# A change to a kernel

A Trainium2 kernel in raw Bass for eight cores. Each change is traced through the code before it is run; then its result is given, and at the end why.

## The inputs

From the reference program:

~~~python
D_MODEL = 2048
BATCH = 8
SEQ = 2048
DEPTH = 1
HEAD_DIM = 64
BLOCK = 128
SWA_WINDOW = 128
SWA_Q_HEADS = (D_MODEL // 2) // HEAD_DIM
SWA_KV_HEADS = max(1, SWA_Q_HEADS // 8)
SWA_GROUP = SWA_Q_HEADS // SWA_KV_HEADS
DIFF_V_DIM = 2 * HEAD_DIM
DIFF_HEADS = (D_MODEL // 2) // DIFF_V_DIM
D_FF = -(-(8 * D_MODEL) // (3 * 256)) * 256
PLE_DIM = 256
EPS = 1e-6
W_SWA_Q = SWA_Q_HEADS * HEAD_DIM
W_SWA_KV = SWA_KV_HEADS * HEAD_DIM
W_DIFF_QK = DIFF_HEADS * 2 * HEAD_DIM
W_DIFF_V = DIFF_HEADS * DIFF_V_DIM
IN_WIDTH = W_SWA_Q + 2 * W_SWA_KV + 2 * W_DIFF_QK + W_DIFF_V
SPLITS = tuple(int(c) for c in np.cumsum([W_SWA_Q, W_SWA_KV, W_SWA_KV, W_DIFF_QK, W_DIFF_QK]))
MIX_WIDTH = W_SWA_Q + W_DIFF_V
kernel_name = "hybrid_swa_sink_diff_attn_block"
def setup_inputs(seed: int = 0) -> dict:
    key = jax.random.key(seed)
    ks = jax.random.split(key, 24)
    f32 = jnp.float32
    def w(k, shape, fan_in):
        return jax.random.normal(k, shape, f32) * (fan_in ** -0.5)
    def gain(k, shape):
        return 1.0 + 0.01 * jax.random.normal(k, shape, f32)
    return {
        "x": jax.random.normal(ks[0], (BATCH, SEQ, D_MODEL), f32),
        "p": jax.random.normal(ks[1], (DEPTH, BATCH, SEQ, PLE_DIM), f32),
        "g_attn": gain(ks[2], (DEPTH, D_MODEL)),
        "w_in": w(ks[3], (DEPTH, D_MODEL, IN_WIDTH), D_MODEL),
        "qn_swa": gain(ks[4], (DEPTH, HEAD_DIM)),
        "kn_swa": gain(ks[5], (DEPTH, HEAD_DIM)),
        "sinks": jax.random.normal(ks[6], (DEPTH, SWA_Q_HEADS), f32),
        "qn_diff": gain(ks[7], (DEPTH, HEAD_DIM)),
        "kn_diff": gain(ks[8], (DEPTH, HEAD_DIM)),
        "lambda_q1": 0.1 * jax.random.normal(ks[9], (DEPTH, HEAD_DIM), f32),
        "lambda_k1": 0.1 * jax.random.normal(ks[10], (DEPTH, HEAD_DIM), f32),
        "lambda_q2": 0.1 * jax.random.normal(ks[11], (DEPTH, HEAD_DIM), f32),
        "lambda_k2": 0.1 * jax.random.normal(ks[12], (DEPTH, HEAD_DIM), f32),
        "g_sub": gain(ks[13], (DEPTH, DIFF_V_DIM)),
        "w_out": w(ks[14], (DEPTH, MIX_WIDTH, D_MODEL), MIX_WIDTH),
        "g_ffn": gain(ks[15], (DEPTH, D_MODEL)),
        "w_gate": w(ks[16], (DEPTH, D_MODEL, D_FF), D_MODEL),
        "w_up": w(ks[17], (DEPTH, D_MODEL, D_FF), D_MODEL),
        "w_down": w(ks[18], (DEPTH, D_FF, D_MODEL), D_FF),
        "g_ple": gain(ks[19], (DEPTH, D_MODEL)),
        "w_ple_gate": w(ks[20], (DEPTH, D_MODEL, D_MODEL), D_MODEL),
        "w_ple_proj": w(ks[21], (DEPTH, PLE_DIM, D_MODEL), PLE_DIM),
        "g_ple_out": gain(ks[22], (DEPTH, D_MODEL)),
    }
~~~

## The kernel

This version passes the check below. Parts that the changes do not touch are left out, as marked.

~~~python
import numpy as np
from contextlib import ExitStack
import concourse.bass as bass
import concourse.mybir as mybir
from concourse.bass_utils import run_bass_kernel_spmd
F32 = mybir.dt.float32
BF16 = mybir.dt.bfloat16
ALU = mybir.AluOpType
AF = mybir.ActivationFunctionType
AX = mybir.AxisListType
S = 2048
D = 2048
HT = S // 2
DFF = 5632
NF = DFF // 128
EPS = 1e-6
NEG = -30000.0
C_GATTN, C_GFFN, C_GPLE, C_GPO = 0, 16, 32, 48
C_QNS, C_KNS, C_QND, C_KND, C_GSUB = 64, 65, 66, 67, 68
C_SINK = 69
C_LQ1, C_LK1, C_LQ2, C_LK2 = 77, 141, 205, 269
C_SROW = 333
C_GSROW = 349
NCST = 480
class Once:
    def __init__(self, eng):
        self.eng = eng
        self.seen = {}
    def wait_ge(self, sem, v):
        if v > self.seen.get(sem.name, 0):
            self.eng.wait_ge(sem, v)
            self.seen[sem.name] = v
class Plan:
    def __init__(self):
        self.steps = []
        self.qk = []
        self.vc = []
        self.clk = 0.0
        self.soon = []
        self.busy = False
        self.ring = 0
        self.fil = []
        self.credit = 0.0
        self.nbank = 0
        self.banks = [7, 3, 4, 5, 6]
        self.nsc = 0
        self.nev = 0
        self.ntp = 0
        self.nod = 0
        self.build()
    def step(self, *s):
        self.steps.append(s)
    def spend(self, ns):
        self.clk += ns
        self.settle()
    def settle(self, force=False):
        if self.busy:
            return
        self.busy = True
        while self.soon:
            i = min(range(len(self.soon)), key=lambda a: self.soon[a][0])
            if self.soon[i][0] > self.clk and not force:
                break
            self.soon.pop(i)[1]()
        self.busy = False
    def later(self, ns, fn):
        self.soon.append((self.clk + ns, fn))
    def rbank(self):
        b = self.ring % 3
        self.ring += 1
        return b
    def pbank(self):
        b = self.banks[self.nbank % len(self.banks)]
        self.nbank += 1
        return b
    def fill(self, ns):
        self.credit += ns
        while self.fil and self.credit > 0:
            t0 = self.clk
            c, fn = self.fil.pop(0)
            fn()
            self.spend(c)
            self.credit -= self.clk - t0
    def fill_all(self):
        self.credit = 0.0
        while self.fil:
            c, fn = self.fil.pop(0)
            fn()
            self.spend(c)
    def fill_cost(self):
        return sum(c for c, _ in self.fil) * 1.1
    def qk_chunk(self, wi, c0, tc, dst):
        me = {}
        wait_ss = 4300
        def mm(k):
            if k == 0:
                me['ch'] = len(self.qk)
                self.qk.append((wi, c0, tc, self.pbank(), dst))
            self.step('mm', me['ch'], k)
            if k == 15:
                self.step('square', me['ch'])
                self.later(800, split)
        def split():
            self.step('split', me['ch'])
            self.later(wait_ss, ss)
        def ss():
            self.step('ss', me['ch'], self.rbank())
            self.clk += 432
            self.later(900, lambda: self.step('fin', me['ch']))
        return [(216, lambda k=k: mm(k)) for k in range(16)]
    def v_chunk(self, wi, c0, ncol, tb0, dst):
        me = {}
        nt = 512 // ncol
        def mm(i, k):
            if i == 0 and k == 0:
                me['vc'] = len(self.vc)
                self.vc.append((wi, c0, ncol, tb0, self.pbank(), dst))
            self.step('vm', me['vc'], i, k)
            if i == nt - 1 and k == 15:
                self.step('vout', me['vc'])
        return [(ncol * 0.43, lambda i=i, k=k: mm(i, k)) for i in range(nt) for k in range(16)]
    def wload(self, wi):
        return [(0, lambda: self.step('wload', wi))] if wi < 17 else []
    def head_qk(self, h, wi):
        out = []
        for tc in range(4):
            out += self.qk_chunk(wi, 0, tc, ('dq', h))
            out += self.qk_chunk(wi, 128, tc, ('dk', h))
        return out + self.wload(wi + 3)
    def pair_v(self, pr, wi, half):
        out = []
        for j in range(half * 4, half * 4 + 4):
            out += self.v_chunk(wi, 0, 256, j * 2, ('dv', pr, j))
        return out + (self.wload(wi + 3) if half == 1 else [])
    def head_zero(self, s, then):
        for i in range(4):
            self.later(300 + 4500 * i, lambda i=i: self.step('zero', s, i))
        self.later(300 + 4500 * 4, then)
    def build(self):
        for pc in range(4):
            self.step('stat', 0, pc)
            if pc == 0:
                self.step('wload', 0)
        self.step('wload', 1)
        self.step('statfin', 0, self.rbank())
        for k in range(16):
            self.step('norm', 0, k)
        self.step('wload', 2)
        for tc in range(4):
            jobs = [self.qk_chunk(0, 0, tc, ('sk', 0)), self.v_chunk(0, 128, 128, tc * 4, ('sv', tc))]
            for qi in range(4):
                jobs.append(self.qk_chunk(1 + qi // 2, (qi % 2) * 128, tc, ('sq', 0, qi)))
            if tc < 3:
                for pc, dl in enumerate((0, 1500, 5000, 8000)):
                    self.later(dl, lambda pc=pc, tc=tc: self.step('stat', tc + 1, pc))
                self.later(11500, lambda tc=tc: self.step('statfin', tc + 1, self.rbank()))
                for k in range(16):
                    self.later(12500 + 600 * k, lambda k=k, tc=tc: self.step('norm', tc + 1, k))
            if tc == 3:
                self.step('table')
            for ji, jb in enumerate(jobs):
                for c, fn in jb:
                    fn()
                    self.spend(c)
                if tc == 3 and ji in (1, 3, 5):
                    self.step('wload', 3 + ji // 2)
        self.nbank = 0
        self.banks = [3, 4, 5]
        for wi in (3, 4):
            for cc in range(2):
                for tc in range(4):
                    self.fil += self.qk_chunk(wi, cc * 128, tc, ('sq', 1, (wi - 3) * 2 + cc))
            self.fil += self.wload(wi + 3)
        self.local_group(0)
        self.step('ones', 0)
        self.head_zero(0, lambda: self.step('aug', 0))
        self.fil += self.pair_v(0, 5, 0) + self.pair_v(0, 5, 1) + self.head_qk(0, 6)
        self.local_group(1)
        vw = {1: 7, 2: 10, 3: 13}
        qw = [5, 8, 9, 11, 12, 14, 15, 16]
        for h in range(7):
            if h == 0:
                self.head_zero(1, lambda: self.step('aug', 1))
            else:
                self.step('aug', h + 1)
            if h < 6:
                pr = h // 2 + 1
                if h % 2 == 0:
                    self.step('ones', pr)
                self.fil += self.pair_v(pr, vw[pr], h % 2)
            self.fil += self.head_qk(h + 1, qw[h + 1])
            if h == 6:
                self.step('gramload')
            self.diff_head(h)
        self.fil += self.gram()
        self.diff_head(7)
        self.ring = 0
        self.tail = len(self.steps)
        self.rbank = lambda: 6
        self.settle(True)
    def local_group(self, g):
        ratio = self.fill_cost() / (31 * 2 * (216 + 112) + 16 * 240)
        q = []
        def front(n, par, kb):
            i = self.nsc
            self.nsc += 1
            self.step('lscore', i, g, n, par, kb, self.rbank())
            self.spend(216)
            self.fill(ratio * 216)
            return i
        def back(n, par, kb, i):
            self.step('lval', i, g, n, par, kb)
            self.spend(112)
            self.fill(ratio * 112)
            if kb == n:
                self.step('lout', i, g, n, par)
                if par == 1:
                    self.later(1100, lambda: tpose(n))
        def tpose(n):
            self.step('ltp', g, n, self.rbank())
            self.clk += 240
        for n in range(16):
            for par in range(2):
                for kb in ((n - 1, n) if n > 0 else (n,)):
                    q.append((n, par, kb, front(n, par, kb)))
                    if len(q) > 3:
                        back(*q.pop(0))
        while q:
            back(*q.pop(0))
        self.fill_all()
    def diff_head(self, h):
        bnd = 1600.0
        attn = 2 * sum((512 - max(0, j - 4 * c) * 128) * 0.84 for c in range(4) for j in range(4 * c + 4))
        ratio = max(0.0, (self.fill_cost() - 8 * bnd) / attn)
        q = []
        def front(c, m, j):
            n = 512 - max(0, j - 4 * c) * 128
            i = self.nsc
            self.nsc += 1
            self.step('score', i, h, c, m, j, self.rbank())
            self.spend(n * 0.42)
            self.fill(ratio * n * 0.42)
            return i
        def back(c, m, j, i):
            if j == 0:
                self.fill(bnd)
            self.step('val', i, h, c, m, j)
            n = 512 - max(0, j - 4 * c) * 128
            self.spend(n * 0.42)
            self.fill(ratio * n * 0.42)
            if j == 4 * c + 3:
                self.step('out', i, h, c, m)
                if m == 1:
                    self.later(4000, lambda: fin1(c))
        def fin1(c):
            self.step('orstd', h, c)
            self.later(1200, lambda: fin2(c))
        def fin2(c):
            self.step('onorm', h, c)
            self.later(3500, lambda: fin3(c))
        def fin3(c):
            self.step('tp', h, c, self.rbank())
            self.clk += 240
        for c in range(4):
            self.step('hook', h, c)
            for m in range(2):
                for j in range(4 * c + 4):
                    q.append((c, m, j, front(c, m, j)))
                    if len(q) > 3:
                        back(*q.pop(0))
        while q:
            back(*q.pop(0))
        self.fill_all()
    def gram(self):
        out = [(4000, lambda: None)]
        for m in range(2):
            for k in range(16):
                out.append((110, lambda m=m, k=k: self.step('gmm', m, k)))
        out.append((0, lambda: self.step('gout')))
        out.append((1500, lambda: None))
        for tc in range(4):
            for mt in range(2):
                for i in range(4):
                    out.append((216, lambda tc=tc, mt=mt, i=i: self.step('pmm', tc, mt, i)))
                out.append((1500, lambda tc=tc, mt=mt: self.step('pout', tc, mt)))
        return out
def build_nc():
    nc = bass.Bass("TRN2", target_bir_lowering=False)
    dt_in = lambda n, s, d=F32: nc.dram_tensor(n, s, d, kind="ExternalInput").ap()
    xT = dt_in("xT", [D, S])
    pT = dt_in("pT", [256, S])
    w_in = dt_in("w_in", [17, 128, 16, 256])
    w_out = dt_in("w_out", [8, 128, 16, 256])
    w_gate = dt_in("w_gate", [NF // 2, 128, 16, 256])
    w_up = dt_in("w_up", [NF // 2, 128, 16, 256])
    w_down = dt_in("w_down", [16, 128, NF, 128])
    w_pg = dt_in("w_pg", [8, 128, 16, 256])
    w_pp = dt_in("w_pp", [256, D])
    w_ppT = dt_in("w_ppT", [128, 16, 256])
    cstd = dt_in("cst", [128, NCST])
    tb_swa = dt_in("tb_swa", [128, 4096])
    aug = dt_in("aug", [48, S])
    tb_c = dt_in("tb_c", [128, 256])
    outT = nc.dram_tensor("outT", [D, S], F32, kind="ExternalOutput").ap()
    hbuf = nc.dram_tensor("hbuf", [D, S], F32, kind="Internal").ap()
    ybuf = nc.dram_tensor("ybuf", [D, S], BF16, kind="Internal").ap()
    ubuf = nc.dram_tensor("ubuf", [D, HT], BF16, kind="Internal").ap()
    vbuf = nc.dram_tensor("vbuf", [D, HT], BF16, kind="Internal").ap()
    xv = xT.rearrange("(kc p) s -> p kc s", p=128)
    yv = ybuf.rearrange("(kc p) s -> p kc s", p=128)
    ubv = ubuf.rearrange("(kc p) s -> p kc s", p=128)
    vbv = vbuf.rearrange("(kc p) s -> p kc s", p=128)
# ... lines 313 to 318 left out
    QK, VC = plan.qk, plan.vc
    nqk = len(QK)
    ch_of = {(c[4], c[2]): i for i, c in enumerate(QK)}
    vc_of = {c[5]: i for i, c in enumerate(VC)}
    last_of_w = {}
    for st_ in plan.steps:
        if st_[0] == 'mm':
            last_of_w[QK[st_[1]][0]] = ('qk', st_[1])
        if st_[0] == 'vm':
            last_of_w[VC[st_[1]][0]] = ('v', st_[1])
# ... lines 329 to 332 left out
    DVE_CASTS = min(i for i, c in enumerate(QK) if c[0] >= 8)
    ARENA_B = 204 * 1024
    with ExitStack() as st:
        T = lambda name, shape, dt: st.enter_context(nc.sbuf_tensor(name, shape, dt))
        sem = lambda name: st.enter_context(nc.semaphore(name))
# ... lines 338 to 346 left out
        psall = st.enter_context(nc.psum_tensor("psall", [128, 4096], F32))
        ps = [psall[:, i * 512:(i + 1) * 512] for i in range(8)]
        psb = [a.bitcast(BF16) for a in ps]
        def at(kb, shape, dt):
            esz = 2 if dt == BF16 else 4
            n = int(np.prod(shape[1:]))
            off = int(kb * 1024)
            assert off + n * esz <= ARENA_B
            v = arena[:, off // 2:(off + n * esz) // 2]
            if dt != BF16:
                v = v.bitcast(dt)
            if len(shape) == 3:
                v = v.rearrange("p (a b) -> p a b", a=shape[1], b=shape[2])
            return v
        xpc = [at(142 + 8 * i, [128, 4, 512], F32) for i in range(6)]
        uT = at(0, [128, 16, S], BF16)
        wB = [at(64 + 8 * i, [128, 16, 256], BF16) for i in range(3)]
        uq = [at(88 + 16 * i, [128, 4, S], BF16) for i in range(2)]
        kg = [[at(120 + 8 * g + 4 * m, [128, S], BF16) for m in range(2)] for g in range(2)]
        vag = [at(136 + 3 * g, [128, 16, 66], BF16) for g in range(2)]
        tbl = at(152, [128, 8, 512], F32)
        yst = [at(168 + 4 * i, [128, 4, 512], BF16) for i in range(2)]
        ebuf = [at(176 + i, [128, 512], BF16) for i in range(6)]
        ta = [at(182 + 2 * i, [128, 512], F32) for i in range(3)]
        yk = [at(188 + i, [128, 512], BF16) for i in range(2)]
        sqn = [at(190 + 2 * i, [128, 512], F32) for i in range(2)]
        hi = [at(194 + i, [128, 512], BF16) for i in range(2)]
        lo = [at(196 + i, [128, 512], BF16) for i in range(2)]
        rt = [at(198 + 2 * i, [128, 512], F32) for i in range(3)]
        dq = [[at(88 + 16 * s_ + 4 * m, [128, S], BF16) for m in range(2)] for s_ in range(2)]
        dk = [[at(96 + 16 * s_ + 4 * m, [128, S], BF16) for m in range(2)] for s_ in range(2)]
        vd = [at(o, [128, 16, 130], BF16) for o in (142, 147, 120, 125)]
        atb = [at(o, [128, 4, 128], F32) for o in (130, 132)]
        od = [at(o, [128, 4, 128], F32) for o in (134, 168)]
        sqd = at(170, [128, 4, 128], F32)
        ytk = [at(o, [128, 4, 128], BF16) for o in (172, 173)]
        ys = [at(o, [128, 512], BF16) for o in (174, 175, 182)]
        acc_e = at(104, [128, 512], F32)
        acc_o = at(106, [128, 512], F32)
        sqx = [at(108 + 2 * i, [128, 512], F32) for i in range(4)]
        rtx = at(116, [128, 512], F32)
        lam_t = at(118, [128, 128], F32)
        pT_g = at(160, [128, 2, S], BF16)
        wpT = at(152, [128, 16, 256], BF16)
        ghi = at(88, [128, 2, 256], BF16)
        glo = at(89, [128, 2, 256], BF16)
        ptmp = at(184, [128, 512], F32)
        pss = [at(144 + 2 * i, [128, 512], F32) for i in range(4)]
        rstd3 = at(174, [128, S], F32)
        rstd2 = at(182, [128, S], F32)
        sil = [at(163 + 2 * i, [128, 512], F32) for i in range(5)]
        wg = [at(120, [128, 16, 256], BF16), at(136, [128, 16, 256], BF16)]
        wu = [at(128, [128, 16, 256], BF16), at(144, [128, 16, 256], BF16)]
        wd = [at(152 + 11 * i, [128, NF, 128], BF16) for i in range(2)]
        yT = at(0, [128, 16, S], BF16)
        wC = [at(64 + 8 * i, [128, 16, 256], BF16) for i in range(2)]
        ht = [at(80, [128, HT], F32), at(84, [128, HT], F32), at(144, [128, HT], F32)]
        xc = [at(o, [128, HT], F32) for o in (136, 140, 186, 190)]
        sqC = at(148, [128, HT], F32)
        ust = [at(168 + 2 * i, [128, HT], BF16) for i in range(2)]
        rall = at(196, [128, S], F32)
        uF = at(88, [128, 16, HT], BF16)
        u0p = at(0, [128, 16, HT], BF16)
        aT = at(0, [128, NF, HT], BF16)
        h1 = [at(136 + 4 * i, [128, HT], F32) for i in range(3)]
        us = [at(148 + 2 * i, [128, HT], BF16) for i in range(2)]
        sqE = at(190, [128, HT], F32)
        pTb = at(32, [128, 2, S], BF16)
        wpp = at(40, [128, 2, D], BF16)
        h3 = [at(64 + 4 * i, [128, HT], F32) for i in range(5)]
        o3 = [at(o, [128, HT], F32) for o in (84, 136, 140, 144)]
        sg = [at(152 + 2 * i, [128, 512], F32) for i in range(4)]
        tt = [at(160 + 2 * i, [128, 512], F32) for i in range(4)]
        wp = [at(o, [128, 16, 256], BF16) for o in (120, 128, 48, 56)]
        maskb = cb[:, 0:128]
        ident = cb[:, 128:256]
        g_of = {'sk': cst[:, C_KNS:C_KNS + 1], 'sq': drv[:, 0:1], 'dq': drv[:, 1:2], 'dk': cst[:, C_KND:C_KND + 1]}
        gsr = cst[:, C_GSROW:C_GSROW + 128]
        gs_bc = bass.AP(gsr.tensor, gsr.offset, [list(gsr.ap[0]), [0, 4], [1, 128]])
        smc = lambda i: sm[:, i * 4:i * 4 + 4]
        def wide(ap, n):
            return bass.AP(ap.tensor, ap.offset, [list(ap.ap[0]), [1, 4], [0, n]])
        def O_of(h, m):
            b0 = (6, 4)[m] if h == 7 else 6
            return psall[:, b0 * 512:(b0 + 2) * 512].rearrange("p (a b) -> p a b", a=4, b=256), b0
        order = [(nb * 4 + n2, hf) for nb in range(4) for hf in (1, 0) for n2 in range(4)]
        H1C = [6, 5, 5]
        HTC = [11, 11, 10]
        d_cst, d_cb, d_tbl, d_gram = sem("d_cst"), sem("d_cb"), sem("d_tbl"), sem("d_gram")
        d_x, d_wB, d_kd = sems("d_x", 6), sems("d_wB", 3), sems("d_kd", 4)
        d_aug, d_yst, d_ys, d_yT = sems("d_aug", 2), sems("d_yst", 2), sems("d_ys", 3), sems("d_yT", 2)
        d_wC, d_xc, d_ht, d_ust = sems("d_wC", 2), sems("d_xc", 4), sems("d_ht", 3), sems("d_ust", 2)
        d_wg, d_wu, d_wd = sems("d_wg", 2), sems("d_wu", 2), sems("d_wd", 2)
        d_u, d_v, d_h1, d_h1s, d_us = sem("d_u"), sem("d_v"), sems("d_h1_", 3), sems("d_h1s", 3), sems("d_us", 2)
        d_wp, d_pp = sems("d_wp", 4), sem("d_pp")
        d_h3, d_o3 = sems("d_h3", 5), sems("d_o3", 4)
        s_lam, s_lexp, s_setup, s_vones, s_zero = sem("s_lam"), sem("s_lexp"), sem("s_setup"), sem("s_vones"), sem("s_zero")
        s_xsq, s_acce, s_acco, s_stat = sem("s_xsq"), sem("s_acce"), sem("s_acco"), sem("s_stat")
        s_xln, s_rtx, s_norm = sem("s_xln"), sem("s_rtx"), sem("s_norm")
        s_mm, s_sq, s_hia, s_hiv, s_lo = sem("s_mm"), sem("s_sq"), sem("s_hia"), sem("s_hiv"), sem("s_lo")
        s_ss, s_ln, s_rt, s_fin = sem("s_ss"), sem("s_ln"), sem("s_rt"), sem("s_fin")
        s_vm, s_vout = sem("s_vm"), sem("s_vout")
        s_sc, s_add, s_exp, s_mask, s_val = sem("s_sc"), sem("s_add"), sem("s_exp"), sem("s_mask"), sem("s_val")
        s_den, s_rec, s_oev = sem("s_den"), sem("s_rec"), sem("s_oev")
        s_ltp, s_yst = sem("s_ltp"), sem("s_yst")
        s_od, s_odq, s_osum, s_oln, s_ors = sem("s_od"), sem("s_odq"), sem("s_osum"), sem("s_oln"), sem("s_ors")
        s_odn, s_ytk, s_tp, s_ys = sem("s_odn"), sem("s_ytk"), sem("s_tp"), sem("s_ys")
        s_gm, s_ghi, s_glo, s_pm, s_pd, s_pss = sem("s_gm"), sem("s_ghi"), sem("s_glo"), sem("s_pm"), sem("s_pd"), sem("s_pss")
        s_r3m, s_r3l, s_r3 = sem("s_r3m"), sem("s_r3l"), sem("s_r3")
        s_op, s_h, s_u, s_hsq, s_hacc, s_haccv = sem("s_op"), sem("s_h"), sem("s_u"), sem("s_hsq"), sem("s_hacc"), sem("s_haccv")
        s_r1m, s_r1l, s_r1 = sem("s_r1m"), sem("s_r1l"), sem("s_r1")
        s_gate, s_up, s_t1, s_t2, s_sil, s_a = sem("s_gate"), sem("s_up"), sem("s_t1"), sem("s_t2"), sem("s_sil"), sem("s_a")
        s_dn, s_h1, s_v, s_esq, s_eacc, s_eaccv = sem("s_dn"), sem("s_h1"), sem("s_v"), sem("s_esq"), sem("s_eacc"), sem("s_eaccv")
        s_r2m, s_r2l, s_r2 = sem("s_r2m"), sem("s_r2l"), sem("s_r2")
        s_pg, s_pp, s_sgs, s_sig, s_tt, s_tm, s_out = (sem("s_pg"), sem("s_pp"), sem("s_sgs"), sem("s_sig"), sem("s_tt"),
                                                       sem("s_tm"), sem("s_out"))
        def tensor(pe):
            w = Once(pe)
            free = {b: (s_vones, 0) for b in range(8)}
            nst = 0
            nev = 0
            def steps(todo):
                nonlocal nst, nev
                for p in todo:
                    kind = p[0]
                    if kind == 'statfin':
                        tc, b = p[1], p[2]
                        w.wait_ge(*free[b])
                        w.wait_ge(s_setup, 1)
                        w.wait_ge(s_acce, tc * 7 + 7)
                        pe.matmul(ps[b], lhsT=ones_f[:], rhs=acc_e, start=True, stop=False)
                        w.wait_ge(s_acco, tc * 7 + 7)
                        pe.matmul(ps[b], lhsT=ones_f[:], rhs=acc_o, start=False, stop=True).then_inc(s_stat, 1)
                        free[b] = (s_xln, tc + 1)
                    elif kind == 'mm':
                        ch, k = p[1], p[2]
                        wi, c0, tc, b, dst = QK[ch]
                        if k == 0:
                            w.wait_ge(*free[b])
                            w.wait_ge(d_wB[wi % 3], 16 * (wi // 3 + 1))
                        w.wait_ge(s_norm, tc * 16 + k + 1)
                        mm = pe.matmul(ps[b], lhsT=wB[wi % 3][:, k, c0:c0 + 128], rhs=uT[:, k, tc * 512:tc * 512 + 512],
                                       start=k == 0, stop=k == 15)
                        if k == 15:
                            mm.then_inc(s_mm, 1)
                            free[b] = (s_fin, ch + 1)
                    elif kind == 'ss':
                        ch, b = p[1], p[2]
                        w.wait_ge(*free[b])
                        w.wait_ge(s_lo, ch + 1)
                        pe.matmul(ps[b], lhsT=blk_b[:], rhs=hi[ch % 2], start=True, stop=False)
                        pe.matmul(ps[b], lhsT=blk_b[:], rhs=lo[ch % 2], start=False, stop=True).then_inc(s_ss, 1)
                        free[b] = (s_ln, ch + 1)
                    elif kind == 'vm':
                        vc, i, k = p[1], p[2], p[3]
                        wi, c0, ncol, tb0, b, dst = VC[vc]
                        if i == 0 and k == 0:
                            w.wait_ge(*free[b])
                            w.wait_ge(d_wB[wi % 3], 16 * (wi // 3 + 1))
                        t = tb0 + i
                        w.wait_ge(s_norm, (t // 4) * 16 + k + 1)
                        mm = pe.matmul(ps[b][:, i * ncol:(i + 1) * ncol], lhsT=uT[:, k, t * 128:t * 128 + 128],
                                       rhs=wB[wi % 3][:, k, c0:c0 + ncol], start=k == 0, stop=k == 15)
                        if i == 512 // ncol - 1 and k == 15:
                            mm.then_inc(s_vm, 1)
# ... lines 512 to 547 left out
                    elif kind == 'score':
                        i, h, c, m, j, b = p[1:]
                        N = 512 - max(0, j - 4 * c) * 128
# ... lines 551 to 557 left out
                    elif kind == 'val':
# ... lines 559 to 561 left out
                        V = vd[((h // 2) % 2) * 2 + h % 2]
# ... lines 563 to 606 left out
            def oproj(n, pr, k0, k1):
# ... lines 608 to 613 left out
                for k in range(k0, k1):
# ... lines 615 to 619 left out
                    for t in range(2):
                        c0 = (2 * pr + t) * 512
                        mm = pe.matmul(ps[bb[t]], lhsT=wC[n // 2 % 2][:, k, (n % 2) * 128:(n % 2) * 128 + 128],
                                       rhs=yT[:, k, c0:c0 + 512], start=k == 0, stop=k == 15)
                        if k == 15:
                            mm.then_inc(s_op, 1)
# ... lines 626 to 640 left out
            for hf in range(2):
                for f in range(NF):
                    F = hf * NF + f
# ... lines 644 to 725 left out
        def scalar(act):
# ... lines 727 to 730 left out
            def steps(todo):
                for p in todo:
# ... lines 733 to 776 left out
                    elif kind == 'ltp':
# ... lines 778 to 780 left out
                        if n % 4 == 0:
                            w.wait_ge(d_yst[n // 4 % 2], 16 * (g * 2 + n // 8))
                        c0 = (n % 4) * 128
                        act.activation(out=y[:, :, c0:c0 + 128], in_=psb[b][:, 0:512].rearrange("p (a b) -> p a b", a=4, b=128),
                                       func=AF.Copy).then_inc(s_yst, 1)
                    elif kind == 'score':
                        i, h, c, m, j, b = p[1:]
                        N = 512 - max(0, j - 4 * c) * 128
# ... lines 789 to 867 left out
        def vector(dve):
# ... lines 869 to 885 left out
            w.wait_ge(s_setup, 3)
            dve.tensor_scalar(out=drv[:, 3:4], in0=drv[:, 3:4], scalar1=-0.2, scalar2=None, op0=ALU.add, op1=ALU.bypass)
            dve.tensor_scalar(out=gsr, in0=gsr, scalar1=0.8, scalar2=None, op0=ALU.mult, op1=ALU.bypass).then_inc(s_setup, 1)
            w.wait_ge(s_setup, 4)
# ... lines 890 to 896 left out
            def steps(todo):
                nonlocal nev, nrec, nsd
                for p in todo:
                    kind = p[0]
                    if kind == 'stat':
                        tc, pc = p[1:]
                        for k in range(pc * 4, pc * 4 + 4):
                            if k >= 2 and k % 2 == 0:
                                num = tc * 7 + (k - 2) // 2
                                w.wait_ge(s_xsq, tc * 16 + k + 1)
                                w.wait_ge(s_acce, num)
                                dve.tensor_tensor(out=acc_e, in0=acc_e, in1=sqx[(tc * 14 + k - 2) % 4], op=ALU.add).then_inc(s_acce, 1)
                    elif kind == 'norm':
                        tc, k = p[1:]
# ... lines 911 to 915 left out
                    elif kind == 'split' and p[1] >= DVE_CASTS:
# ... lines 917 to 919 left out
                        dve.tensor_copy(out=hi[ch % 2], in_=sqn[ch % 2]).then_inc(s_hiv, 1)
                    elif kind == 'fin':
                        ch = p[1]
                        wi, c0, tc, b, dst = QK[ch]
                        t0, t1 = tc * 512, tc * 512 + 512
                        gc = g_of[dst[0]]
                        w.wait_ge(s_rt, ch + 1)
                        if dst[0] == 'sq':
                            dve.scalar_tensor_tensor(out=uq[dst[1]][:, dst[2], t0:t1], in0=ps[b], scalar=gc, in1=rt[ch % 3],
                                                     op0=ALU.mult, op1=ALU.mult).then_inc(s_fin, 1)
                        else:
                            if dst[0] == 'sk':
                                lo_t, hi_t = kg[0][0], kg[1][1]
                            else:
                                w.wait_ge(s_zero, 1 + 4 * (dst[1] % 2 + 1))
                                lo_t, hi_t = (dq if dst[0] == 'dq' else dk)[dst[1] % 2]
                            dve.scalar_tensor_tensor(out=lo_t[0:64, t0:t1], in0=ps[b][0:64, :], scalar=gc[0:64, :],
                                                     in1=rt[ch % 3][0:64, :], op0=ALU.mult, op1=ALU.mult)
                            dve.scalar_tensor_tensor(out=hi_t[64:128, t0:t1], in0=ps[b][64:128, :], scalar=gc[64:128, :],
                                                     in1=rt[ch % 3][64:128, :], op0=ALU.mult, op1=ALU.mult).then_inc(s_fin, 1)
                    elif kind == 'vout':
                        vc = p[1]
                        wi, c0, ncol, tb0, b, dst = VC[vc]
                        nt = 512 // ncol
                        src = ps[b].rearrange("p (a b) -> p a b", a=nt, b=ncol)
                        w.wait_ge(s_vm, vc + 1)
                        if dst[0] == 'sv':
                            dve.tensor_copy(out=vag[0][:, tb0:tb0 + nt, 0:64], in_=src[:, :, 0:64])
                            dve.tensor_copy(out=vag[1][:, tb0:tb0 + nt, 0:64], in_=src[:, :, 64:128]).then_inc(s_vout, 1)
                        else:
                            v0 = dst[1] % 2 * 2
                            dve.tensor_copy(out=vd[v0][:, tb0:tb0 + nt, 0:128], in_=src[:, :, 0:128])
                            dve.tensor_copy(out=vd[v0 + 1][:, tb0:tb0 + nt, 0:128], in_=src[:, :, 128:256]).then_inc(s_vout, 1)
                    elif kind == 'lscore':
# ... lines 954 to 957 left out
                        dve.tensor_tensor(out=ta[i % 3], in0=ps[b], in1=tbl[:, (0 if kb == n else 1) * 4 + g * 2 + par, :],
                                          op=ALU.add).then_inc(s_add, 1)
                    elif kind == 'lout':
                        i, g, n, par = p[1:]
                        O = ps[6 + par].rearrange("p (a b) -> p a b", a=4, b=128)
                        e0 = (g * 2 + par) * 4
                        d4, r4 = smc(nev % 4 * 2), smc(nev % 4 * 2 + 1)
                        w.wait_ge(s_val, i + 1)
                        dve.tensor_tensor(out=d4, in0=O[:, :, 64], in1=est[:, e0:e0 + 4], op=ALU.add).then_inc(s_den, 1)
                        w.wait_ge(s_den, nev + 1)
                        dve.reciprocal(out=r4, in_=d4).then_inc(s_rec, 1)
# ... lines 969 to 980 left out
                    elif kind == 'out':
                        i, h, c, m = p[1:]
                        o = h * 4 + c
                        O = O_of(h, m)[0]
# ... lines 985 to 987 left out
                        w.wait_ge(s_rec, nev + 1)
                        dst = atb[o % 2] if m == 0 else od[o % 2]
                        dve.tensor_tensor(out=dst, in0=O[:, :, 0:128], in1=wide(r4, 128), op=ALU.mult).then_inc(s_oev, 1)
                        nev += 1
                        if m == 1:
                            w.wait_ge(s_oev, nev)
                            dve.scalar_tensor_tensor(out=dst, in0=dst, scalar=drv[:, 3:4], in1=atb[o % 2], op0=ALU.mult,
                                                     op1=ALU.add).then_inc(s_od, 1)
                            w.wait_ge(s_od, o + 1)
                            w.wait_ge(d_yst[0], 64)
                            dve.tensor_tensor(out=sqd, in0=dst, in1=dst, op=ALU.mult).then_inc(s_odq, 1)
                            w.wait_ge(s_odq, o + 1)
                            dve.reduce_sum(out=smc(8 + o % 8), in_=sqd, axis=AX.X).then_inc(s_osum, 1)
# ... lines 1001 to 1032 left out
            for n in range(16):
                for pr in range(2):
# ... lines 1035 to 1040 left out
                    for t in range(2):
                        w.wait_ge(s_op, 2 * oi + t + 1)
                        dve.tensor_tensor(out=ht[oi % 3][:, t * 512:t * 512 + 512], in0=ps[bb[t]], in1=xc[oi % 4][:, t * 512:t * 512 + 512],
                                          op=ALU.add).then_inc(s_h, 1)
                    if n == 15:
                        r = rall[:, pr * HT:(pr + 1) * HT]
                        w.wait_ge(s_hsq, oi + 1)
                        w.wait_ge(s_hacc, 27 + pr)
                        dve.tensor_tensor(out=r, in0=r, in1=sqC, op=ALU.add).then_inc(s_haccv, 1)
            for hf in range(2):
                for f in range(NF):
# ... lines 1052 to 1072 left out
                for n in range(16):
# ... lines 1074 to 1076 left out
                    for t in range(2):
                        o = h1[n % 3][:, t * 512:t * 512 + 512]
                        w.wait_ge(s_dn, 2 * di + t + 1)
                        dve.tensor_tensor(out=o, in0=ps[bb[t]], in1=o, op=ALU.add).then_inc(s_h1, 1)
                    if n == 15:
                        r = rstd2[:, hf * HT:(hf + 1) * HT]
                        w.wait_ge(s_esq, di + 1)
                        w.wait_ge(s_eacc, hf * 14 + 14)
                        dve.tensor_tensor(out=r, in0=r, in1=sqE, op=ALU.add).then_inc(s_eaccv, 1)
            for i, (n, hf) in enumerate(order):
                gb, eb = ((0, 1), (2, 3)) if i % 2 == 0 else ((4, 5), (6, 7))
                for t in range(2):
                    v = 2 * i + t
                    c0 = hf * HT + t * 512
                    w.wait_ge(s_pg, v + 1)
                    w.wait_ge(s_r2, hf * 2 + t + 1)
                    dve.tensor_tensor(out=sg[v % 4], in0=ps[gb[t]], in1=rstd2[:, c0:c0 + 512], op=ALU.mult).then_inc(s_sgs, 1)
                    w.wait_ge(s_pp, v + 1)
                    w.wait_ge(s_r3, 4)
                    w.wait_ge(s_out, v - 3)
                    dve.scalar_tensor_tensor(out=tt[v % 4], in0=ps[eb[t]], scalar=cst[:, C_GPO + n:C_GPO + n + 1],
                                             in1=rstd3[:, c0:c0 + 512], op0=ALU.mult, op1=ALU.mult).then_inc(s_tt, 1)
                    w.wait_ge(s_sig, v + 1)
                    w.wait_ge(s_tt, v + 1)
                    dve.tensor_tensor(out=tt[v % 4], in0=tt[v % 4], in1=sg[v % 4], op=ALU.mult).then_inc(s_tm, 1)
        def gpsimd(pool):
# ... lines 1103 to 1107 left out
            def free_w(wi):
                kind, c = last_of_w[wi]
                w.wait_ge(s_mm if kind == 'qk' else s_vm, c + 1)
            def steps(todo):
                nonlocal nz
                for p in todo:
                    kind = p[0]
                    if kind == 'stat':
                        tc, pc = p[1:]
                        for k in range(pc * 4, pc * 4 + 4):
                            if k >= 2 and k % 2 == 1:
                                num = tc * 7 + (k - 2) // 2
                                w.wait_ge(s_xsq, tc * 16 + k + 1)
                                w.wait_ge(s_acco, num)
                                pool.tensor_tensor(out=acc_o, in0=acc_o, in1=sqx[(tc * 14 + k - 2) % 4], op=ALU.add).then_inc(s_acco, 1)
                    elif kind == 'wload':
                        wi = p[1]
# ... lines 1125 to 1166 left out
                    elif kind == 'pout' and p[2] == 1:
                        tc = p[1]
                        w.wait_ge(s_pd, tc * 2 + 2)
                        pool.tensor_tensor(out=pss[tc], in0=pss[tc], in1=ptmp, op=ALU.add).then_inc(s_pss, 1)
            steps(front)
            steps(tail)
            for n in range(16):
# ... lines 1174 to 1181 left out
                for pr in range(2):
                    oi = 2 * n + pr
                    if 0 < n < 15:
                        r = rall[:, pr * HT:(pr + 1) * HT]
                        w.wait_ge(s_hsq, oi + 1)
                        w.wait_ge(s_hacc, oi - 3)
                        pool.tensor_tensor(out=r, in0=r, in1=sqC, op=ALU.add).then_inc(s_hacc, 1)
            for hf in range(2):
                for fp in range(22):
# ... lines 1191 to 1214 left out
                for n in range(16):
# ... lines 1216 to 1225 left out
                    if 0 < n < 15:
                        r = rstd2[:, hf * HT:(hf + 1) * HT]
                        w.wait_ge(s_esq, di + 1)
                        w.wait_ge(s_eacc, hf * 14 + n - 1)
                        pool.tensor_tensor(out=r, in0=r, in1=sqE, op=ALU.add).then_inc(s_eacc, 1)
            w.wait_ge(s_dn, 64)
            pool.dma_start(out=wpp, in_=w_pp_v).then_inc(d_pp, 16)
            pool.dma_start(out=pTb, in_=pT_v).then_inc(d_pp, 16)
            for i, (n, hf) in enumerate(order):
# ... lines 1235 to 1243 left out
                for t in range(2):
                    v = 2 * i + t
                    w.wait_ge(s_tm, v + 1)
                    pool.tensor_tensor(out=o3[i % 4][:, t * 512:t * 512 + 512], in0=tt[v % 4], in1=h3[i % 5][:, t * 512:t * 512 + 512],
                                       op=ALU.add).then_inc(s_out, 1)
        def sync(sp):
            w = Once(sp)
            def load_x(i):
                tc, pc = i // 4, i % 4
                sp.dma_start(out=xpc[i % 6], in_=xv[:, pc * 4:(pc + 1) * 4, tc * 512:(tc + 1) * 512]).then_inc(d_x[i % 6], 16)
            def load_xc(oi):
                n, pr = oi // 2, oi % 2
                sp.dma_start(out=xc[oi % 4], in_=xT[n * 128:(n + 1) * 128, pr * HT:(pr + 1) * HT]).then_inc(d_xc[oi % 4], 16)
            def load_y(k0, k1):
                sp.dma_start(out=yT[:, k0:k1, :], in_=yv[:, k0:k1, :]).then_inc(d_yT[k0 // 14], 16)
            def steps(todo):
                for p in todo:
                    kind = p[0]
                    if kind == 'norm' and p[2] % 4 == 3:
                        i = p[1] * 4 + p[2] // 4
                        if i + 6 < 16:
                            w.wait_ge(s_norm, 4 * i + 4)
                            load_x(i + 6)
                    elif kind == 'fin' and QK[p[1]][4][0] == 'sk':
                        tc = QK[p[1]][2]
                        t0, t1 = tc * 512, tc * 512 + 512
# ... lines 1270 to 1290 left out
                    elif kind == 'hook' and p[1:] == (7, 0):
                        w.wait_ge(s_mm, nqk)
                        w.wait_ge(s_vm, len(VC))
                        for q in range(2):
                            w.wait_ge(d_yst[q], 64)
# ... lines 1296 to 1324 left out
                def load_h1(n):
                    sp.dma_start(out=h1[n % 3], in_=hbuf[n * 128:(n + 1) * 128, hf * HT:(hf + 1) * HT]).then_inc(d_h1[n % 3], 16)
# ... lines 1327 to 1356 left out
            def load_h3(i):
                n, hf = order[i]
                w.wait_ge(d_h1s[n % 3], 16 * (hf * H1C[n % 3] + n // 3 + 1))
                if hf == 0:
                    w.wait_ge(d_h1s[n % 3], 16 * H1C[n % 3])
                sp.dma_start(out=h3[i % 5], in_=hbuf[n * 128:(n + 1) * 128, hf * HT:(hf + 1) * HT]).then_inc(d_h3[i % 5], 16)
# ... lines 1363 to 1385 left out
def _tables():
# ... lines 1387 to 1391 left out
    for kind in range(2):
        dist = (q - k) if kind == 0 else (q - k + 128.0)
        valid = (dist >= 0) & (dist < 128)
        for g in range(2):
            for par in range(2):
                for i in range(4):
                    H = 8 * g + 2 * i + par
# ... lines 1399 to 1410 left out
def _pack_consts(g_attn, g_ffn, g_ple, g_ple_out, qn_swa, kn_swa, qn_diff, kn_diff, g_sub, sinks, lq1, lk1, lq2, lk2):
# ... lines 1412 to 1416 left out
    c[:, C_QNS] = np.tile(qn_swa, 2)
    c[:, C_KNS] = np.tile(kn_swa, 2)
    c[:, C_QND] = np.tile(qn_diff, 2)
    c[:, C_KND] = np.tile(kn_diff, 2)
# ... lines 1421 to 1435 left out
def _blocks(w, nc):
    k, n = w.shape
    return np.ascontiguousarray(w.reshape(k // 128, 128, n // nc, nc).transpose(2, 1, 0, 3))
def _w_in_cols():
    r = lambda a, n: list(range(a, a + n))
    cols = r(1024, 256) + r(0, 1024)
    qk = lambda h: r(1280 + h * 128, 128) + r(2304 + h * 128, 128)
    vv = lambda pr: r(3328 + pr * 256, 256)
    cols += vv(0) + qk(0) + vv(1) + qk(1) + qk(2) + vv(2) + qk(3) + qk(4) + vv(3) + qk(5) + qk(6) + qk(7)
    return np.asarray(cols)
def kernel(x, p, g_attn, w_in, qn_swa, kn_swa, sinks, qn_diff, kn_diff,
# ... lines 1447 to 1463 left out
    for b in range(8):
        m = dict(shared)
        m["xT"] = np.ascontiguousarray(x[b].T)
        m["pT"] = np.ascontiguousarray(p[0, b].T)
        in_maps.append(m)
    nc = build_nc()
    res = run_bass_kernel_spmd(nc, in_maps, core_ids=list(range(8)))
# ... lines 1471 to 1473 left out
~~~

## The check

Each version is built for the chip and then run in the instruction-level simulator with its race detector on. The run must end, and the outputs must be finite and agree with the reference within bounds. A version can fail by a data race, a semaphore race, a deadlock, NaN or inf, wrong values, a read of memory that it has not written, or a refusal by the build. The simulator fills memory that was never written with NaN and refuses most reads of bytes that still belong to an earlier tile.

## Change 1, to the kernel above

~~~diff
--- before.py
+++ after.py
@@ -39,6 +39,7 @@
         self.soon = []
         self.busy = False
         self.ring = 0
+        self.rings = 3
         self.fil = []
         self.credit = 0.0
         self.nbank = 0
@@ -66,7 +67,7 @@
     def later(self, ns, fn):
         self.soon.append((self.clk + ns, fn))
     def rbank(self):
-        b = self.ring % 3
+        b = self.ring % self.rings
         self.ring += 1
         return b
     def pbank(self):
@@ -178,6 +179,9 @@
         self.local_group(1)
         vw = {1: 7, 2: 10, 3: 13}
         qw = [5, 8, 9, 11, 12, 14, 15, 16]
+        self.ring = 0
+        self.rings = 2
+        self.banks = [2, 3]
         for h in range(7):
             if h == 0:
                 self.head_zero(1, lambda: self.step('aug', 1))
@@ -229,7 +233,7 @@
             back(*q.pop(0))
         self.fill_all()
     def diff_head(self, h):
-        bnd = 1600.0
+        bnd = 0.0
         attn = 2 * sum((512 - max(0, j - 4 * c) * 128) * 0.84 for c in range(4) for j in range(4 * c + 4))
         ratio = max(0.0, (self.fill_cost() - 8 * bnd) / attn)
         q = []
@@ -427,7 +431,7 @@
         def wide(ap, n):
             return bass.AP(ap.tensor, ap.offset, [list(ap.ap[0]), [1, 4], [0, n]])
         def O_of(h, m):
-            b0 = (6, 4)[m] if h == 7 else 6
+            b0 = (6, 4)[m]
             return psall[:, b0 * 512:(b0 + 2) * 512].rearrange("p (a b) -> p a b", a=4, b=256), b0
         order = [(nb * 4 + n2, hf) for nb in range(4) for hf in (1, 0) for n2 in range(4)]
         H1C = [6, 5, 5]
~~~

### Trace

1. Hunks in order.
 - `self.rings = 3` is a new plan field.
 - `rbank` takes `self.ring % self.rings`.
 - After `local_group(1)`: `ring = 0`, `rings = 2` (score and sum banks 0, 1), `banks = [2, 3]` for projection chunks.
 - `bnd` goes from 1600.0 to 0.0, which alters the interleave of fills with attention.
 - `O_of` gives banks 6, 7 for m=0 and 4, 5 for m=1 in every head, not only in head 7.

2. Ring of two. `free[b]` is set as each PE user of a bank is emitted, as in `free[b] = (s_ln, ch + 1)`, so a smaller ring means earlier waits on the score's consumer. The plan emits three scores ahead; where no `ss` or `tp` takes a bank in between, a reused bank needs only the exponent of a score two earlier. The score's own wait lines are left out. Nothing printed closes a cycle here.

3. Two projection banks. Does chunk ch+2 start before the `ss` of ch is emitted? `mm` k=0 waits for `(s_fin, ch+1)`, and `fin` needs `ss` from the same PE stream. `split` falls due 800 after the last `mm` is emitted, and `ss` 4300 later. A chunk costs 16·216 = 3456.
 Head 0's fill is 8·3456 + 4·32·110.08 = 41738; times 1.1 it is 45912. `attn` is 2·0.84·17408 = 29245, so ratio = 1.57. One chunk is thus accompanied by about 2200 of attention: 5660 elapsed, against about 4900 plus rounding. This closes narrowly in the steady state.

4. Banks handed over at the border. Before head 0, `nbank` has counted 16 + 8 + 8 = 32 chunks over [3, 4, 5]. Number 31, the last (`('dk', 0)`, tc 3), lies in 31 % 3 = 1, bank 4. Number 30 lies in bank 3. The first new chunk takes `banks[0]` = 2.
 Bank 4 is now also the first bank of O for m=1 in head 0; formerly heads 0 to 6 kept O in 6 and 7.

5. When does chunk 31 end? In `local_group(1)` the fill is 8·3522 + 27648 = 55828, times 1.1 = 61410. The divisor is 62·328 + 16·240 = 24176, so ratio = 2.54. Credit given is only 2.54·20336 = 51655, so at least 4170 is left for `fill_all()`. All of chunk 31 (3456) therefore runs there and ends at the group's end; call that T. Its last `mm` is emitted at T−216, so `split` is due at T+584 and `ss` no earlier than T+4884.

6. When is the first m=1 `val` of head 0 emitted? `back` runs once more than three are queued. Before `back(0, 1, 0)` come the fronts of m=0 (1280 columns), the fronts of m=1 (1280) and the backs of m=0 (1280): 3840·0.42 = 1613. Fill adds 1.57·1613 = 2532. `fill(bnd)` now adds nothing. Overshoot is at most one 110 item, and chunk 30's `ss` can add 432. The latest time is about T+4690, before T+4884. So PE's stream holds `val` (h=0, c=0, m=1, j=0) ahead of `ss` for chunk 31.

7. Consequence. Bank 4's entry is `free[b] = (s_fin, ch + 1)`. `fin` of chunk 31 waits for `s_rt`, which follows `s_ln` and `s_ss`, and `s_ss` comes from the `ss` matmul further down PE's stream. If `val` waits on `free` for the banks `O_of` returns, PE waits for work behind itself. The Trainium skill's PSUM page states that matmuls start and complete in program order, so `ss` cannot pass. The wait lines of `val` are left out; were there no such wait, `val` would overwrite bank 4 while `fin` still has to read `ps[b]`.

8. Does head 7 show the same? There `gram()` begins with `(4000, lambda: None)`, which alone pushes the m=1 `val` to about 5600 after the head's start, past the `ss` of the last chunk; and that chunk (number 111, 111 % 2 = 1) lies in bank 3, not in O's banks, so the `val` does not wait for it in any case. Head 0 has no such spacer, and its first `fil` items are cheap `vm` steps.

9. `tail` and `rbank = lambda: 6` are unaltered. In heads 1 to 6, banks 4 and 5 belong to O alone, so the border at head 0 is the only handover of these two banks from projection chunks to O.

10. Forecast: the fixed plan order puts the bank-4 `val` before the `ss` that frees bank 4, on every schedule. With `O_of` returning `b0` beside the view, a `free`-based wait is the likeliest reading, and PE then hangs. A data race on bank 4 is the lesser alternative.

Verdict before the run: it deadlocks (chance of passing: 8 in 100).

### Result

The version deadlocked.

~~~text
DeadlockException: Deadlock detected!
simulate(): machine quiescent with 5 timeline(s) still parked — deadlock:
  Core 0: ACT waits for PE, PE waits for DVE, DVE waits for ACT.
  Core 0: ACT is stuck at I-21354 (EventSemaphore, just before kernel.py:773): s_ss (Sem184) is 43 and must be >= 44. PE I-2742 (Matmult, kernel.py:502) would add 1, but comes 10 instructions after I-2732, where PE is stuck; 56 more instructions would add to it.
  Core 0: PE is stuck at I-2732 (EventSemaphore, just before kernel.py:577): s_fin (Sem187) is 43 and must be >= 44. DVE I-25758 (TensorScalarPtr, kernel.py:942) would add 1, but comes 2 instructions after I-25756, where DVE is stuck; 56 more instructions would add to it.
  Core 0: DVE is stuck at I-25756 (EventSemaphore, just before kernel.py:940): s_rt (Sem186) is 43 and must be >= 44. ACT I-21358 (Activation, kernel.py:775) would add 1, but comes 4 instructions after I-21354, where ACT is stuck; 56 more instructions would add to it.
  Core 0: PL is stuck at I-29753 (EventSemaphore, just before kernel.py:1138): s_hiv (Sem182) is 0 and must be >= 1. DVE I-25833 (TensorCopy, kernel.py:924) would add 1, but comes 77 instructions after I-25756, where DVE is stuck; 55 more instructions would add to it.
  Core 0: SP is stuck at I-30669 (EventSemaphore, just before kernel.py:1289): s_ys (Sem208) is 0 and must be >= 1. DVE I-25796 (TensorCopy, kernel.py:1021) would add 1, but comes 40 instructions after I-25756, where DVE is stuck; 31 more instructions would add to it.
~~~

## Trying a fix

Step 7 found this fault. Chunk 43 (20 + 16 + 8 chunks), the trace's border job 31, holds bank 4: PE at I-2732 needs s_fin 44, DVE needs s_rt 44, ACT needs s_ss 44, and the s_ss add is I-2742, ten instructions behind PE.

~~~diff
--- before.py
+++ after.py
@@ -93,5 +93,5 @@
     def qk_chunk(self, wi, c0, tc, dst):
         me = {}
-        wait_ss = 4300
+        wait_ss = 1500
         def mm(k):
             if k == 0:
~~~

With 1500, ss falls due at T+2084 and fin near T+3416, about T+4060 with rounding; the m=1 val comes no earlier than T+4145. The same line pulls each fin before the chunk that reuses one of two banks, where an out or tp on DVE could otherwise intervene. The split still precedes ss. The new risk is that earlier ss steps reshuffle the whole plan, including ring order, around waits that are left out. Chance of passing: 82 in 100.

The patched version passed the check.

The run confirms the cure: with `wait_ss = 1500` the border `ss` goes ahead of the `val`. It proves neither the steady-state count nor a chip, as the patched version was not run on one. All change 1's lines stay. The patch gives up spacing between `split` and `ss` in every phase. "reshuffle the whole plan" is too wide: steps before the first `ss` keep their order. `pbank` still has no check on `fin`; the order rests on estimated times.

## Why change 1 failed

An engine cannot wait for work later in its own stream. This comes from the code and the message: `mm` leaves `free[b] = (s_fin, ch + 1)`, and the changed `b0 = (6, 4)[m]` lets a `val` of head 0 wait on it while the `ss` that leads to `fin` is still to come on PE. The Pool and SP waits follow from that cycle.

The kernel before the change kept O in banks 6 and 7 in heads 0 to 6, so no projection bank passed to O at this border.

A chip would hang too: the PSUM page has matmuls start and complete in program order, and the semaphore cannot rise otherwise.

The trace in hindsight. Steps 4 to 7 decided it: bank 4, `ss` at T+4884 against `val` by about T+4690, and the `s_fin` wait. Recounted, 3840·0.42 = 1613 and 1.57·1613 = 2532 hold.

Step 7 rested on left-out `val` lines and guessed the wait; the result confirms it, so its second outcome, an overwrite of bank 4, did not occur. Step 6 notes that `fill(bnd)` adds nothing, but the trace does not count the old value: with 1600 the ratio would be 1.13, so the `val` would come near 1613 + 1826 + 3200 = T+6640, after `ss`; not run. By this count the new banks and `bnd = 0.0` together make the cycle. The patched version moves the other side of the same comparison, and passed.

To carry over. When a PSUM bank passes to another use at a phase border, check that the in-order engine's plan emits the work that frees the bank before the new user's wait, and recompute this whenever a spacing constant such as `bnd` or `wait_ss` is changed.
